# A change to a kernel

A Trainium2 kernel in raw Bass. Each change is traced through the code before it is run; then its result is given, and at the end why.

## The inputs

From the reference program:

~~~python
D_MODEL = 1024
BATCH = 1
SEQ = 1024
DEPTH = 1
DEC_BATCH = 8
DEC_SEQ = 1
PAST_LEN = 2048
PAGE_SIZE = 128
N_HEADS = 8
HEAD_DIM = 64
ATTN_WIDTH = N_HEADS * HEAD_DIM
IDX_HEADS = 4
IDX_DIM = 64
TOPK_MAX = 256
QUERY_BLOCK = 128
ROPE_THETA = 500000.0
ROPE_FRACTION = 4
CHUNK = 128
GMLP_GROUPS = 4
GMLP_WIDTH = D_MODEL // 2
N_GROUPS = 4
EXPERTS_PER_GROUP = 8
EXPERT_DIM = D_MODEL // 4
TOP_K_IN_GROUP = 2
LN_EPS = 1e-5
DEEPNORM_ALPHA = (2 * DEPTH) ** 0.25
DEEPNORM_BETA = (8 * DEPTH) ** -0.25
NEG_INF = -1e30
kernel_name = 'hybrid_dsa_gmlp_hmoe_decode_step'
~~~

The reference program's inputs, by name, type and shape:

~~~text
x_prompt: float32 [1, 1024, 1024]
x_sample: float32 [8, 1, 1024]
cache_k: float32 [160, 128, 8, 64]
cache_v: float32 [160, 128, 8, 64]
cache_kidx: float32 [160, 128, 64]
page_table: int32 [8, 16]
w_in: float32 [1024, 4932]
gate_bias: float32 [2, 1024]
ln_v_g: float32 [512]
ln_v_b: float32 [512]
w_spatial: float32 [4, 128, 128]
b_spatial: float32 [4, 128]
w_branch_a: float32 [512, 1024]
w_branch_b: float32 [512, 1024]
w_o: float32 [1024, 1024]
ln1_g: float32 [1024]
ln1_b: float32 [1024]
w_router_group: float32 [1024, 4]
b_router_group: float32 [4]
w_router_expert: float32 [4, 1024, 8]
b_router_expert: float32 [4, 8]
w_expert_gate: float32 [4, 8, 1024, 256]
w_expert_up: float32 [4, 8, 1024, 256]
w_expert_down: float32 [4, 8, 256, 1024]
ln2_g: float32 [1024]
ln2_b: float32 [1024]
~~~

## The kernel

This version passes the check below. Parts that the changes do not touch are left out, as marked.

~~~python
import math
from contextlib import ExitStack
import numpy as np
import concourse.bass as bass
from concourse import mybir
F32 = mybir.dt.float32
BF16 = mybir.dt.bfloat16
I32 = mybir.dt.int32
U32 = mybir.dt.uint32
ALU = mybir.AluOpType
ACT = mybir.ActivationFunctionType
AX = mybir.AxisListType
P = 128
D = 1024
KC = D // P
SEQ = 1024
N_SAMPLE = 8
NT = SEQ // P
TILES = NT + 1
TOK = TILES * P
HEADS = 8
HD = 64
AW = HEADS * HD
IDX_HEADS = 4
# ... lines 25 to 32 left out
GROUPS = 4
BUFS = 3
TOPK = 256
# ... lines 36 to 41 left out
class Chain:
    def __init__(self, eng, sem, start=0):
        self.eng, self.sem, self.n = eng, sem, start
    def __call__(self, ins, wait=True):
        ins.then_inc(self.sem, 1)
        self.n = self.n + 1
        if wait:
# ... lines 49 to 55 stand in the diff
    with nc.cleanup_on_exit(), ExitStack() as ctx:
        def sb(name, shape, dt=F32):
            return ctx.enter_context(nc.sbuf_tensor(name, shape, dt))
        def sem(name):
            return nc.alloc_semaphore(name)
        ident, wi, score, score_s, x_all, early = (keep[n] for n in ("ident", "wi", "score", "score_s", "x_all", "early"))
        qT, kT, w_uv, w_uv_in = (keep[n] for n in ("qT", "kT", "w_uv", "w_uv_in"))
# ... lines 63 to 70 left out
        zs = z[1][:, 0:AW]
# ... lines 72 to 81 left out
        ps = keep["ps_mixer"]
        TURN, DOT = 2, 4
# ... lines 84 to 89 left out
        few_in, rest_in, const_in, table_in = sem("x_few_in"), sem("x_rest_in"), sem("const_in"), sem("table_in")
# ... lines 91 to 99 left out
        few_out = sem("few_out")
# ... lines 101 to 112 left out
        units = [(t, p) for t in range(TOPK // P, NT) for p in range(IDX_HEADS // 2)]
# ... lines 114 to 120 left out
        def load_pages(eng, i, odd):
            with eng.Fori(0, PAGES) as n:
                page = eng.value_load(table[0:1, bass.ds(n + (odd * PAIRS + i) * PAGES, 1)],
                                      min_val=0, max_val=ins["kidx_pool"].shape[0] - 1)
                eng.dma_start(kidx[i % 2][odd * HD:(odd + 1) * HD, bass.ds(n * P, P)],
                              ins["kidx_pool"][bass.ds(page, 1)]).then_inc((upper_in if odd else lower_in)[i % 2], 16)
# ... lines 127 to 137 left out
        def _(sp):
# ... lines 139 to 141 left out
            sp.dma_start(w[:, 0, 0:2 * AW], ins["w_qkvi"][0, :, 0:2 * AW]).then_inc(w_first_in, 16)
            sp.dma_start(x_all[:, 0, 0:P], ins["x_tiles"][0, :, 0, :]).then_inc(x_first_in, 16)
            for k in range(KC):
# ... lines 145 to 148 left out
                if k == KC - 2:
                    sp.dma_start(rot[:], ins["rot"]).then_inc(const_in, 16)
                    sp.dma_start(ident[:], ins["ident"]).then_inc(const_in, 16)
            load_x(1)
            sp.dma_start(cap[:], ins["causal_cap"]).then_inc(const_in, 16)
# ... lines 154 to 157 left out
            sp.wait_ge(roped, 1)
            sp.dma_start(outs["k_all"][SEQ:, :], zs[FEW:FEW + N_SAMPLE, :]).then_inc(few_out, 16)
# ... lines 160 to 165 stand in the diff
                    sp.wait_ge(acc_full, 1 + 4 * NT)
                    for k in range(KC // 2, KC):
                        sp.dma_start(keep["w_uv"](k), ins["w_uv"][:, k, :]).then_inc(keep["w_uv_in"][k], 16)
                sp.wait_ge(roped, t + 2)
                sp.dma_start(outs["k_all"][t * P:(t + 1) * P, :], z[j][:, AW:2 * AW]).then_inc(stored[j], 16)
                sp.dma_start(outs["kidx_all"][t * P:(t + 1) * P, :], z[j][:, (ROPE_HEADS - 1) * HD:ROPE_HEADS * HD]).then_inc(stored[j], 16)
                sp.wait_ge(acc_read, AFTER_FEW + 5 * t + 5)
                sp.dma_start(outs["v_all"][t * P:(t + 1) * P, :], vb[j][:]).then_inc(stored[j], 16)
# ... lines 174 to 177 left out
                if t == NT - 2:
                    sp.wait_ge(few_scored, 5)
                    for k in range(KC // 2):
# ... lines 181 to 187 stand in the diff
        def _(pe):
            def first_tiles():
                def first_few(k, bs):
                    for b in bs:
                        c0, c1 = cols[b]
                        mm = nc.tensor.matmul(ps[b * FEW:(b + 1) * FEW, FEW_BANK, 0:c1 - c0], x_few[:, k, :], w[:, k, c0:c1],
# ... lines 194 to 196 left out
                def first_rows(k, bs):
                    for b in bs:
                        c0, c1 = cols[b]
# ... lines 200 to 220 left out
            def make(t, g):
# ... lines 222 to 224 left out
                c0, c1 = cols[g]
# ... lines 226 to 245 left out
            def pick():
                pe.wait_ge(turned_read, 1)
                pe.wait_ge(acc_read, AFTER_FEW + 4)
                for h, to in ((h, to) for h in range(IDX_HEADS) for to in (0, HD)):
                    half = (h % 2) * HD
# ... lines 251 to 341 left out
        def _(act):
            def read_first():
# ... lines 344 to 346 left out
                nc.scalar.copy(zs[:, 0:wide], ps[:, FEW_BANK, 0:wide]).then_inc(acc_read, 1)
                for rows in (slice(0, 2 * FEW), slice(3 * FEW, 4 * FEW)):
                    nc.scalar.copy(zs[rows, wide:], ps[rows, FEW_BANK, wide:AW]).then_inc(acc_read, 1)
                act.wait_ge(picked, 1)
                nc.scalar.mul(wi[0:N_SAMPLE, TILES - 1, :], ps[0:N_SAMPLE, WI_BANK, 0:IDX_HEADS],
                              HD ** -0.5 * IDX_HEADS ** -0.5).then_inc(acc_read, 1)
            def read(t, g):
# ... lines 354 to 360 stand in the diff
                if g < 2:
                    nc.scalar.copy(z[t % 2][:, g * AW:(g + 1) * AW], ps[:, bank, :]).then_inc(acc_read, 1)
                elif g == 2:
                    nc.scalar.copy(z[t % 2][:, 2 * AW:ROPE_HEADS * HD],
# ... lines 365 to 367 left out
                else:
                    nc.scalar.copy(vb[t % 2][:], ps[:, bank, :]).then_inc(acc_read, 1)
            def rectify(n):
                width = (units[n][0] + 1) * P
                for e in range(2):
# ... lines 373 to 376 left out
                    banks = ps[:, DOT + 2 * e:DOT + 2 * e + 2, :].rearrange("p b c -> p (b c)")
                    nc.scalar.activation(relu[e][:, 0:width], banks[:, 0:width], ACT.Relu).then_inc(rectified, 1)
            def read_score(c, n):
                act.wait_ge(few_scored, n)
                bank, width = (DOT + c, 512) if c < 4 else (DOT, 1)
                nc.scalar.copy(score_s[:, c * 512:c * 512 + width], ps[0:N_SAMPLE, bank, 0:width]).then_inc(few_read, 1)
# ... lines 383 to 405 left out
        def _(dve):
# ... lines 407 to 440 left out
            def make_diagonals():
# ... lines 442 to 450 left out
                for c in range(QUARTERS):
                    last = nc.vector.tensor_tensor(wi_rows[:, c], ident[0:N_SAMPLE, 0:N_SAMPLE].unsqueeze(2).to_broadcast(spread),
# ... lines 453 to 457 left out
            def sum_heads(n):
# ... lines 459 to 461 left out
                for e in range(2):
# ... lines 463 to 465 left out
                    if p == 0 and e == 0:
                        last = nc.vector.tensor_scalar(s, r, weight, None, ALU.mult)
                    else:
                        dve.wait_ge(summed, u)
                        last = nc.vector.scalar_tensor_tensor(s, r, weight, s, ALU.mult, ALU.add)
# ... lines 471 to 499 left out
def staggered(eng, n, stages, par=2, loop=True):
# ... lines 501 to 505 left out
    whole = (n - deep) // par if loop else 0
    for s in range(deep):
        at(s, s, lambda d: s - d >= 0)
    if whole:
        with eng.Fori(0, whole) as i:
            for j in range(par):
                at(i * par + (deep + j), deep + j, lambda d: True)
    for s in range(deep + whole * par, n + deep):
        at(s, s, lambda d: s - d < n)
# ... lines 515 to 520 stand in the diff
            return ctx.enter_context(nc.sbuf_tensor(name, shape, dt))
        def sem(name):
            return nc.alloc_semaphore(name)
        ident, score, score_s = keep["ident"], keep["score"], keep["score_s"]
# ... lines 525 to 564 left out
        rows_f = sb("rows_f", [P, 2 * N_SAMPLE])
        ps = keep["ps_mixer"]
        U, V, MIX, TURN = (6, FEW_UV_BANK), V_BANK, 2, 3
        FEW_SQUARES, FEW = 5, 32
        LAST = TILES - 1
        SETS = ((4, 5, 6), (7, 0, 1))
        def products(at):
            return (1, 2, 0) if at == 5 else (0, 1, 2)
        const_in, bits_in = sem("c_const_in"), sem("bits_in")
        w_uv_in, v_in = keep["w_uv_in"], sem("v_back_in")
# ... lines 575 to 588 left out
        gates_read = sem("gates_read")
# ... lines 590 to 593 left out
        placed = sem("placed")
        place_turned = sem("place_turned")
# ... lines 596 to 601 stand in the diff
        def _(sp):
            sp.dma_start(bits[:], ins["bits"].to_broadcast([P, 32])).then_inc(bits_in, 16)
            for to, name in ((w_sp[:], "w_spatial_t"), (ln_v[:, 0, :], "ln_v_g"), (ln_v[:, 1, :], "ln_v_b"),
# ... lines 605 to 607 left out
                src = ins[name][:, 0:to.shape[1]] if name == "rank" else ins[name]
                sp.dma_start(to, src.to_broadcast([P, src.shape[1]]) if src.shape[0] == 1 else src).then_inc(const_in, 16)
            sp.dma_start(w_gate[0], ins["w_gate"][0]).then_inc(w_gate_in[0], 16)
            sp.wait_ge(normed, 1)
            sp.dma_start(outs["chunk_v"], vb[0][0:N_SAMPLE, :]).then_inc(chunk_out, 16)
            sp.wait_ge(uv_full, NT * 2)
            sp.dma_start(w_gate[1], ins["w_gate"][1]).then_inc(w_gate_in[1], 16)
            sp.dma_start(keep["v"][:], outs["v_all"][0:SEQ, :].rearrange("(t p) n -> p t n", p=P)).then_inc(v_in, 16)
            def store(blk, j, last):
                for p, (c0, n) in enumerate(PIECES):
                    at = j * 3 + p
                    sp.wait_ge(multiplied, (blk - j) * 3 + at + 1)
                    for which, name in ((1, "merged_b"), (0, "gate_a")):
                        if at == 5 and which == 0:
                            sp.wait_ge(gates_read, (blk - j) * 9 + at * 3 + 9)
# ... lines 623 to 633 left out
            sp.wait_ge(v_in, 16)
        @block.tensor
        def _(pe):
# ... lines 637 to 680 left out
            def make_gates(i, ahead=None):
                for j in range(2):
                    pe.wait_ge(w_gate_in[j], i * 16 + 16)
                    for p, (c0, n) in enumerate(PIECES):
                        at = j * 3 + p
                        for which in products(at):
                            if ahead:
                                ahead(at, which)
                            pe.wait_ge(gates_read, i * 18 + at * 3 + products((at + 4) % 6).index(which) + 1)
                            chunks = KC if which < 2 else GROUPS
# ... lines 691 to 699 left out
            def turn_places():
# ... lines 701 to 704 left out
                nc.tensor.transpose(ps[0:1, MIX, 256:256 + N_SAMPLE], score_s[:, PAST:PAST + 1],
                                    ident[0:N_SAMPLE, 0:N_SAMPLE]).then_inc(place_turned, 1)
            seek_at = {(3, 0): 0, (3, 1): 1, (3, 2): 2, (4, 0): 3, (4, 1): 4, (4, 2): 5, (5, 1): 6, (5, 2): 7}
            def find_rows(at, which):
                if (at, which) == (2, 1):
                    turn_places()
                if (at, which) in seek_at:
                    b = seek_at[at, which]
                    pe.wait_ge(hot_ready, b + 1)
                    for g in range(PAGES):
                        mm = nc.tensor.matmul(ps[:, TURN, b * 4:b * 4 + 4], hot[b % HOTS][:, g, :],
                                              ids_by_half[:, b, g, :, :].rearrange("p half c -> p (half c)"),
# ... lines 717 to 722 stand in the diff
            def read_few():
                for g, to in enumerate((u[0], u[0], vb[0], vb[0])):
                    c = slice(g % 2 * QUARTER, (g % 2 + 1) * QUARTER)
                    nc.scalar.copy(to[0:N_SAMPLE, c], ps[g * FEW:g * FEW + N_SAMPLE, FEW_UV_BANK, 0:QUARTER]).then_inc(few_step, 1)
# ... lines 727 to 735 left out
            def read_uv(i):
# ... lines 737 to 740 left out
                nc.scalar.copy(u[j][:], ps[:, U[t % 2], :]).then_inc(uv_read, 1)
# ... lines 742 to 832 left out
        def _(dve):
# ... lines 834 to 884 left out
            dve.wait_ge(const_in, 16 * N_CONST)
# ... lines 886 to 892 left out
            step(nc.vector.scalar_tensor_tensor(place[:], upper[:], -float(P), turned, ALU.mult, ALU.add), wait=False)
# ... lines 894 to 897 left out
            step(nc.vector.tensor_copy(keep["own_taken"][:], ps[0:1, MIX, 256:256 + N_SAMPLE]))
            dve.sem_inc(hot_used, HOTS)
            with dve.Fori(0, N_SAMPLE // HOTS) as i:
                for j in range(HOTS):
                    b = i * HOTS + j
                    dve.wait_ge(hot_used, b + 1)
                    for g in range(PAGES):
                        last = nc.vector.tensor_scalar(hot[j][:, g, :], rank_b[:], place[:, g, bass.ds(b, 1)], None,
                                                       ALU.is_equal)
                    last.then_inc(hot_ready, 1)
# ... lines 908 to 917 stand in the diff
            return ctx.enter_context(nc.sbuf_tensor(name, shape, dt))
        def sem(name):
            return nc.alloc_semaphore(name)
        ident, qT, kT, v, attnT = (keep[n] for n in ("ident", "qT", "kT", "v", "attnT"))
# ... lines 922 to 930 stand in the diff
        shares = sb("shares", [P, AW])
        product = [sb(f"product{half}", [P, AW]) for half in range(2)]
# ... lines 933 to 938 stand in the diff
        probT_s = sb("probT_s", [P, 2, n_qh + 32 - HEADS])
# ... lines 940 to 946 stand in the diff
        exped = sem("exped")
        turned = sem("turned")
        copied = {"dve": sem("chunk_copied_dve"), "act": sem("chunk_copied_act")}
        weighted = sem("weighted")
        inverted = sem("totals_inverted")
        spread = sem("shares_spread")
# ... lines 953 to 959 stand in the diff
        order = list(reversed(range(NT)))
        units = [(t, hp) for t in order for hp in range(PAIRS)]
# ... lines 962 to 973 stand in the diff
            eng.wait_ge(copied[by[i]], copies[i])
        def k_of(b, half):
            return k_half[b // (N_SAMPLE // 2)][:, 2 * (b % (N_SAMPLE // 2)) + half, :]
        def v_of(b, half):
            return v_sel[:, 2 * b + half, :]
        def wait_for_gates_stored(eng):
            for j in range(2):
                eng.wait_ge(keep["made_out"][j], 32 * KC * 3 // 2)
        block = ctx.enter_context(nc.Block())
        @block.sync
        def _(sp):
# ... lines 985 to 990 stand in the diff
        @block.gpsimd
        def _(pool):
            def gather(to, name, b, half, arrived):
                pool.indirect_dma_start(out=to(b, half), out_offset=None, in_=ins[name],
                                        in_offset=bass.IndirectOffsetOnAxis(ap=rows[:, 2 * b + half:2 * b + half + 1], axis=0)
                                        ).then_inc(arrived, 16)
            def gather_own(to, name, b, arrived):
                pool.indirect_dma_start(out=to(b, 0)[0:2, :], out_offset=None, in_=outs[name],
# ... lines 999 to 1034 stand in the diff
                            mm.then_inc(logits, 1)
            def turn_probs(n, c):
                for e in range(2):
                    i = chunk_of[n, e, c]
# ... lines 1039 to 1042 left out
                    for k in range(pieces(n, c)):
                        mm = nc.tensor.transpose(ps[:, TURN + i % 2, k * P:(k + 1) * P],
                                                 probs[n % 2][:, e, (c + k) * P:(c + k + 1) * P], ident[:])
                    mm.then_inc(turned, 1)
            def weigh(n):
                t, hp = units[n]
                if hp == 0 and n > 0:
                    pe.wait_ge(out_read, order.index(t))
                for c in range(t + 1):
                    for e in range(2):
                        if c % 4 == 0:
                            wait_copied(pe, chunk_of[n, e, c])
# ... lines 1055 to 1059 left out
            def spread_shares(t):
# ... lines 1061 to 1064 left out
                for hp in range(PAIRS):
                    for e in range(2):
                        h = 2 * hp + e
                        mm = nc.tensor.matmul(ps[e * HD:(e + 1) * HD, SHARE, hp * P:(hp + 1) * P],
# ... lines 1069 to 1082 stand in the diff
                    mm = nc.tensor.transpose(ps[0:n_qh, 1, half * P:(half + 1) * P], lg[:, half, :], ident[:])
                mm.then_inc(lg_turned, 1)
            def turn_sample_probs():
                pe.wait_ge(p_ready, 1)
                for half in range(2):
                    mm = nc.tensor.transpose(ps[:, 3, half * n_qh:(half + 1) * n_qh], prob_s[:, half * P:(half + 1) * P],
                                             ident[0:n_qh, 0:n_qh])
# ... lines 1090 to 1096 stand in the diff
                            b = 4 * g + j
                            mm = nc.tensor.matmul(ps[32 * j:32 * (j + 1), 1 + 2 * g, :],
                                                  probT_s[:, half, b * HEADS:b * HEADS + 32],
# ... lines 1100 to 1123 stand in the diff
                    weigh(s - 2)
                    if units[s - 2][1] == PAIRS - 1:
# ... lines 1126 to 1132 stand in the diff
            for k in range(AW // P - 1):
                nc.tensor.matmul(ps[:, FIRST_BANK, 0:width], keep["w_a"][:, k, 0:P], attnT[:, k, c0:c0 + width],
                                 start=(k == 0), stop=False)
        def copy_chunk(eng, copy, who, n, c):
            for e in range(2):
                i = chunk_of[n, e, c]
                if by[i] == who:
# ... lines 1140 to 1143 left out
                    copy(probsT[n % 2][:, e, c * P:c * P + wide],
                         ps[:, TURN + i % 2, 0:wide]).then_inc(copied[who], 1)
        @block.scalar
        def _(act):
            for s in range(LAST):
                if 0 <= s - 1 < N:
                    copy_chunk(act, nc.scalar.copy, "act", s - 1, 0)
                if s < N:
                    t, hp = units[s]
                    for e in range(2):
                        act.wait_ge(masked, 2 * s + e + 1)
                        if hp == 0 and e == 0 and s >= 2 * PAIRS:
                            act.wait_ge(spread, order.index(t) - 1)
                        row = probs[s % 2][:, e, 0:(t + 1) * P]
                        h = 2 * hp + e
                        nc.scalar.activation(row, row, ACT.Exp, bias=low[s % 2][:, e:e + 1], scale=-1.0,
                                             accum_out=total[t % 2][:, h:h + 1]).then_inc(exped, 1)
                if s == EXP_AT:
# ... lines 1162 to 1198 stand in the diff
                dve.wait_ge(lg_ready, N_SAMPLE + 1)
                nc.vector.tensor_scalar(stat_s[:, 1:2], stat_s[:, 0:1], -SCALE, None, ALU.mult).then_inc(lg_ready, 1)
# ... lines 1201 to 1204 left out
            def read_sample_probs():
                dve.wait_ge(p_turned, 1)
                nc.vector.tensor_copy(probT_s[:, :, 0:n_qh],
                                      ps[:, 3, 0:2 * n_qh].rearrange("p (a c) -> p a c", a=2)).then_inc(pT_ready, 1)
            def share_out(t):
                dve.wait_ge(weighted, (order.index(t) + 1) * PAIRS)
                dve.wait_ge(shares_in, order.index(t) + 1)
# ... lines 1212 to 1228 stand in the diff
                    nc.vector.reciprocal(total[t % 2][:], total[t % 2][:]).then_inc(inverted, 1)
                if 0 <= s - 1 < N:
                    copy_chunk(dve, nc.vector.tensor_copy, "dve", s - 1, 0)
# ... lines 1232 to 1253 stand in the diff
F = 256
W_BUFS = 4
# ... lines 1256 to 1263 left out
ROUTER = N_GROUPS + N_EXPERTS
LG_ROWS = P // 2 + ROUTER
def merge_route_and_experts(nc, ins, outs, keep, scratch):
    with nc.cleanup_on_exit(), ExitStack() as ctx:
        def sb(name, shape, dt=F32):
            return ctx.enter_context(nc.sbuf_tensor(name, shape, dt))
        def sem(name):
            return nc.alloc_semaphore(name)
        ident, attnT, logits = keep["ident"], keep["attnT"], keep["router_logits"]
# ... lines 1273 to 1319 left out
        after = FREE + 10 * N_EXPERTS + 2 * ROUTER
# ... lines 1321 to 1328 left out
        ps = keep["ps"]
        w_o_in, w_r_in, const_in = sem("w_o_in"), sem("w_r_in"), sem("m_const_in")
# ... lines 1331 to 1353 left out
        only_ready, own_ready = sem("only_filled_ready"), sem("own_place_ready")
# ... lines 1355 to 1358 left out
        units = [(blk, p) for p in (FIRST_PIECE, 0, 2) for blk in range(KC)]
# ... lines 1360 to 1364 left out
        ROUTED, RANKS, TURNED = 2, 5, (6, 7)
        FOLD_AT, FOLD0 = 16, 256
        TURN_AT, ROUTE_AT, LOGITS_AT, RANK_AT = 2, 4, 6, 12
# ... lines 1368 to 1764 left out
def gather_rows(pool, scratch, rows, tokens, e, arrived, tiles=TILES):
# ... lines 1766 to 1770 left out
        def sem(name):
            return nc.alloc_semaphore(f"{tag}_{name}")
        ident, w_gu, w_dn = (keep[n] for n in ("ident", "w_gate_up", "w_down"))
# ... lines 1774 to 1776 left out
        rows, ln1_t = keep["e_rows"], keep["ln1_t"]
# ... lines 1778 to 2004 left out
        def sem(name):
            return nc.alloc_semaphore(f"{tag}_{name}")
        ident, weights, h, ln2, minus_half = (keep[n] for n in ("ident", "weights", "h_rows", "ln2", "minus_half2"))
# ... lines 2008 to 2153 left out
def finish_again(nc, ins, outs, keep, scratch):
    with nc.cleanup_on_exit(), ExitStack() as ctx:
        def sb(name, shape, dt=F32):
            return ctx.enter_context(nc.sbuf_tensor(f"again_{name}", shape, dt))
        ps = keep["ps"]
        last = Finish(nc, outs, keep, scratch, sb, "again", ps, keep["e_rows"])
# ... lines 2160 to 2163 left out
        def _(sp):
# ... lines 2165 to 2168 left out
            for which, name in enumerate(("ln1_g", "ln1_b")):
                sp.dma_start(ln1[which], ins[name].to_broadcast([P, D])).then_inc(h_in, 16)
# ... lines 2171 to 2200 left out
def build(nc, ins, outs, scratch):
    with ExitStack() as whole:
# ... lines 2203 to 2208 stand in the diff
            for name, shape, dt in (("wi", [P, TILES, IDX_HEADS], F32), ("own_taken", [1, N_SAMPLE], F32),
                                    ("rows", [P, 2 * N_SAMPLE], U32), ("qT", [P, AW // P, SEQ + N_SAMPLE], F32),
                                    ("kT", [P, AW // P, SEQ + N_SAMPLE], F32)):
                keep[name] = sb(name, shape, dt, ctx=mixer)
            keep["score"] = [None] * (TOPK // P) + [sb(f"score{t}", [P, (t + 1) * P], ctx=mixer)
# ... lines 2214 to 2220 stand in the diff
                def w_uv(k):
                    home = early if k < KC // 2 else front
# ... lines 2223 to 2233 stand in the diff
        keep["w_gate_up"].append(keep["w_a"][:].rearrange("p a n -> p (a n)").rearrange("p (k n) -> p k n", k=KC))
        keep["w_down"] = [sb(f"w_down{j}", [P, F // P, D], side="right") for j in range(W_AHEAD - 1)]
        keep["w_down"].append(keep["gates"][:, 0:F // P * D].rearrange("p (k n) -> p k n", n=D))
        keep["w_gu_in"], keep["w_dn_in"] = ([whole.enter_context(nc.semaphore(f"{n}_expert{j}")) for j in range(W_BUFS)]
# ... lines 2238 to 2244 left out
        keep["rows_in"] = [whole.enter_context(nc.semaphore(f"e_rows_in{j}")) for j in range(2)]
# ... lines 2246 to 2251 left out
        for tag in ("first", "again"):
            keep[f"{tag}_y_out"] = whole.enter_context(nc.semaphore(f"{tag}_y_out"))
        keep["f_const_in"] = whole.enter_context(nc.semaphore("f_const_in"))
# ... lines 2255 to 2261 left out
def layout(inp):
# ... lines 2263 to 2311 left out
    tile, half, q = stored_at(number // P), number % P // (P // 2), number % (P // 2)
# ... lines 2313 to 2317 left out
def kernel(**inputs):
# ... lines 2319 to 2322 left out
    ins = {k: nc.dram_tensor(f"in_{k}", list(v.shape), mybir.dt.from_np(v.dtype), kind="ExternalInput").ap()
           for k, v in arrays.items()}
    shapes = {"y_all": [SEQ + N_SAMPLE, D], "k_all": [SEQ + N_SAMPLE, AW], "v_all": [SEQ + N_SAMPLE, AW],
              "kidx_all": [SEQ + N_SAMPLE, HD],
# ... lines 2327 to 2333 stand in the diff
    r = run_bass_kernel_spmd(nc, [{f"in_{k}": v for k, v in arrays.items()}], core_ids=[0]).results[0]
    y = np.asarray(r["out_y_all"])
    k, v, ki = (np.asarray(r[f"out_{n}"]) for n in ("k_all", "v_all", "kidx_all"))
    s = slice(SEQ, SEQ + N_SAMPLE)
    return (y[:SEQ].reshape(1, SEQ, D), y[s].reshape(N_SAMPLE, 1, D),
            k[:SEQ].reshape(1, SEQ, HEADS, HD), v[:SEQ].reshape(1, SEQ, HEADS, HD), ki[:SEQ].reshape(1, SEQ, HD),
            k[s].reshape(N_SAMPLE, 1, HEADS, HD), v[s].reshape(N_SAMPLE, 1, HEADS, HD),
            ki[s].reshape(N_SAMPLE, 1, HD), np.asarray(r["out_chunk_v"]).reshape(N_SAMPLE, 1, GW))
~~~

## The check

Each version is built for the chip and then run in the instruction-level simulator with its race detector on. The run must end, and the outputs must be finite and agree with the reference within bounds. A version can fail by a data race, a semaphore race, a deadlock, NaN or inf, wrong values, a read of memory that it has not written, or a refusal by the build. The simulator fills memory that was never written with NaN and refuses most reads of bytes that still belong to an earlier tile.

## Change 1, to the kernel above

~~~diff
--- before.py
+++ after.py
@@ -49,7 +49,7 @@
             self.eng.wait_ge(self.sem, self.n)
 FEW_UV_BANK, QUARTER = 0, GW // 2
 V_BANK = 1
-def project_and_score(nc, ins, outs, keep):
+def project_and_score(nc, ins, outs, keep, scratch):
     BH = N_SAMPLE * IDX_HEADS
     PAIRS = N_SAMPLE // 2
     FEW = 32
@@ -160,6 +160,7 @@
             sp.dma_start(outs["kidx_all"][SEQ:, :],
                          zs[2 * FEW:2 * FEW + N_SAMPLE, IDX_HEADS * HD:(IDX_HEADS + 1) * HD]).then_inc(few_out, 16)
             sp.dma_start(outs["v_all"][SEQ:, :], zs[3 * FEW:3 * FEW + N_SAMPLE, :]).then_inc(few_out, 16)
+            sp.dma_start(scratch["q_few"], zs[0:N_SAMPLE, :]).then_inc(few_out, 16)
             for t in range(NT):
                 j = t % 2
                 if t == NT - 1:
@@ -181,7 +182,7 @@
                         sp.dma_start(keep["w_uv"](k), ins["w_uv"][:, k, :]).then_inc(early_in, 16)
             for j in range(2):
                 sp.wait_ge(stored[j], 48 * NT // 2)
-            sp.wait_ge(few_out, 48)
+            sp.wait_ge(few_out, 64)
             sp.wait_ge(rest_in, 16)
             sp.wait_ge(early_in, 16 * KC // 2)
         @block.tensor
@@ -354,7 +355,7 @@
                 bank = FIRST_BANKS[g] if t == 0 else g % 2
                 act.wait_ge(acc_full, 1 + 4 * t + g + 1)
                 if g == 0 and t == 1:
-                    act.wait_ge(few_out, 48)
+                    act.wait_ge(few_out, 64)
                     act.wait_ge(turned_full, 1)
                 if g == 0 and t >= 2:
                     act.wait_ge(stored[t % 2], 48 * (t // 2))
@@ -515,6 +516,7 @@
 PIECE = (SEQ + N_SAMPLE) // 3
 PIECES = [(n * PIECE, PIECE) for n in range(3)]
 FIRST_PIECE, FIRST_BANK = 1, 3
+FIRST_LOGITS = (4, 2)
 def choose_keys_and_gate(nc, ins, outs, keep, scratch):
     with nc.cleanup_on_exit(), ExitStack() as ctx:
         def sb(name, shape, dt=F32):
@@ -596,6 +598,7 @@
         hot_ready = sem("hot_ready")
         hot_used = sem("hot_used")
         idle = [sem(f"idle{n}") for n in range(3)]
+        found_read = sem("found_read")
         block = ctx.enter_context(nc.Block())
         N_CONST = 11
         @block.sync
@@ -717,6 +720,14 @@
                                               start=(g == 0), stop=(g == PAGES - 1))
                     mm.then_inc(hot_used, 1)
             make_gates(KC // 2 - 1, ahead=find_rows)
+            pe.wait_ge(gates_read, 6 + (KC // 2 - 1) * 18 + 15)
+            pe.wait_ge(found_read, 1)
+            for c in range(2):
+                for e in range(2):
+                    mm = nc.tensor.matmul(ps[:, FIRST_LOGITS[e] + c, :], keep["qT"][e * HD:(e + 1) * HD, 0, (NT - 1) * P:NT * P],
+                                          keep["kT"][e * HD:(e + 1) * HD, 0, c * 512:(c + 1) * 512], start=True, stop=True)
+                    if c == 1:
+                        mm.then_inc(keep["first_logits"], 1)
         @block.scalar
         def _(act):
             act.sem_inc(gates_read, 6)
@@ -908,10 +919,11 @@
             dve.wait_ge(hot_used, N_SAMPLE + HOTS)
             step(nc.vector.tensor_copy(found[:], ps[:, TURN, 0:4 * N_SAMPLE].rearrange("p (n c) -> p n c", c=2)))
             step(nc.vector.scalar_tensor_tensor(rows_f[:], found[:, :, 0], float(P), found[:, :, 1], ALU.mult, ALU.add))
-            step(nc.vector.tensor_copy(keep["rows"][:], rows_f[:]))
+            nc.vector.tensor_copy(keep["rows"][:], rows_f[:]).then_inc(found_read, 1)
 def attend(nc, ins, outs, keep, scratch):
     SCALE = HD ** -0.5
     PAIRS = HEADS // 2
+    Q_AHEAD = 4
     n_qh = N_SAMPLE * HEADS
     with nc.cleanup_on_exit(), ExitStack() as ctx:
         def sb(name, shape, dt=F32):
@@ -922,9 +934,9 @@
         masks = keep["score"]
         own_taken, rows = keep["own_taken"], keep["rows"]
         k_half = [keep["w_a"][:].rearrange("p a (b n) -> p (a b) n", n=AW), sb("k_sel", [P, N_SAMPLE, AW])[:]]
+        probs = [sb(f"probs{j}", [P, 2, SEQ]) for j in range(2)]
         v_sel = sb("v_sel", [P, 2 * N_SAMPLE, AW])
         first = sb("first_masks", [P, 3 * P])
-        probs = [sb(f"probs{j}", [P, 2, SEQ]) for j in range(2)]
         probsT = [sb(f"probsT{j}", [P, 2, SEQ]) for j in range(2)]
         low = [sb(f"low{j}", [P, 2]) for j in range(2)]
         total = [sb(f"total{j}", [P, HEADS]) for j in range(2)]
@@ -933,6 +945,7 @@
         own_f = sb("own_f", [1, N_SAMPLE])
         own_b = sb("own_b", [1, N_SAMPLE], I32)
         own_row = sb("own_row", [2, N_SAMPLE], U32)
+        q_rows = [sb(f"q_rows{j}", [P, AW]) for j in range(Q_AHEAD)]
         lg = sb("lg", [P, 2, n_qh])
         prob_s = sb("prob_s", [n_qh, TOPK])
         stat_s = sb("stat_s", [n_qh, 4])
@@ -940,7 +953,7 @@
         ps = keep["ps"]
         TURN, OUT, SHARE = 4, 6, 7
         const_in, own_in, w_a_in = sem("a_const_in"), sem("own_in"), sem("w_a_in")
-        k_in, v_in = sem("k_sel_in"), sem("v_sel_in")
+        k_in, v_in = ([sem(f"{n}_sel_in{b}") for b in range(N_SAMPLE)] for n in "kv")
         own_ready = sem("own_ready")
         logits = sem("logits")
         masked = sem("masked")
@@ -953,7 +966,7 @@
         shares_in = sem("shares_copied")
         out_read = sem("attn_out_read")
         dve_step = sem("a_dve_step")
-        q_spread = sem("q_spread")
+        q_in = [sem(f"q_rows_in{j}") for j in range(Q_AHEAD)]
         lg_ready = sem("lg_ready")
         lg_turned, s_exped, p_ready, p_turned, pT_ready, s_out, s_copied, s_turned = (
             sem(n) for n in ("lg_turned", "s_exped", "p_ready", "p_turned", "pT_ready", "s_out", "s_copied", "s_turned"))
@@ -962,12 +975,14 @@
         N = len(units)
         LAST = N + 2
         narrow = order.index(3) * PAIRS
-        query_at = {narrow + 2 + b: b for b in range(N_SAMPLE)}
-        MAX_AT, EXP_AT, PROBS_AT, TURN_AT, WEIGH_AT = (max(query_at) + n for n in (1, 2, 3, 4, 5))
+        query_at = {narrow - 2 * N_SAMPLE + 4 + n: (n // 2, n % 2) for n in range(2 * N_SAMPLE)}
+        MAX_AT, EXP_AT, PROBS_AT, TURN_AT, WEIGH_AT, COPY_AT, OUT_AT = (max(query_at) + 2 + n for n in range(7))
         chunks = [(n, e, c) for n, (t, hp) in enumerate(units) for c in range(0, t + 1, 4) for e in range(2)]
         chunk_of = {key: i for i, key in enumerate(chunks)}
         by = ["act" if c == 0 and (units[n][0] >= 4 or e == 0) else "dve" for n, e, c in chunks]
         copies = [by[:i + 1].count(by[i]) for i in range(len(chunks))]
+        def bank_of(n, e):
+            return (FIRST_LOGITS, (0, OUT))[n][e] if n < 2 else 2 * e
         def pieces(n, c):
             return min(4, units[n][0] + 1 - c)
         def wait_copied(eng, i):
@@ -985,6 +1000,11 @@
             wait_for_gates_stored(sp)
             sp.dma_start(first[:], ins["first_masks"]).then_inc(const_in, 16)
             sp.dma_start(own_b[:], ins["rank"][:, 0:N_SAMPLE]).then_inc(own_in, 16)
+            for b in range(N_SAMPLE):
+                if b >= Q_AHEAD:
+                    sp.wait_ge(lg_ready, b - Q_AHEAD + 1)
+                sp.dma_start(q_rows[b % Q_AHEAD][:], scratch["q_few"][b:b + 1, :].to_broadcast([P, AW])
+                             ).then_inc(q_in[b % Q_AHEAD], 16)
             sp.wait_ge(lg_ready, N_SAMPLE // 2)
             sp.dma_start(keep["w_a"][:], ins["w_a"]).then_inc(w_a_in, 16)
             sp.wait_ge(w_a_in, 16)
@@ -999,36 +1019,31 @@
                                         in_offset=bass.IndirectOffsetOnAxis(ap=own_row[:, b:b + 1], axis=0),
                                         bounds_check=SEQ + N_SAMPLE - 1, oob_is_err=False).then_inc(arrived, 16)
             wait_for_gates_stored(pool)
-            def wait_for_turn(n):
-                wait_copied(pool, chunk_of[n, 1, units[n][0] // 4 * 4])
+            def gather_all(to, cache, new, arrived):
+                for n in range(N_SAMPLE + 1):
+                    if n < N_SAMPLE:
+                        for half in range(2):
+                            gather(to, cache, n, half, arrived[n])
+                    if n >= 1:
+                        pool.wait_ge(own_ready, 1)
+                        pool.wait_ge(arrived[n - 1], 32)
+                        gather_own(to, new, n - 1, arrived[n - 1])
+            gather_all(k_of, "cache_k", "k_all", k_in)
+            gather_all(v_of, "cache_v", "v_all", v_in)
             for b in range(N_SAMPLE):
-                wait_for_turn(b)
-                for half in range(2):
-                    gather(k_of, "cache_k", b, half, k_in)
-            pool.wait_ge(own_ready, 1)
-            pool.wait_ge(k_in, 32 * N_SAMPLE)
-            for b in range(N_SAMPLE):
-                wait_for_turn(N_SAMPLE + b)
-                gather_own(k_of, "k_all", b, k_in)
-                gather(v_of, "cache_v", b, 0, v_in)
-            pool.wait_ge(v_in, 16 * N_SAMPLE)
-            for b in range(N_SAMPLE):
-                wait_for_turn(2 * N_SAMPLE + b)
-                gather(v_of, "cache_v", b, 1, v_in)
-                gather_own(v_of, "v_all", b, v_in)
-            pool.wait_ge(k_in, 48 * N_SAMPLE)
-            pool.wait_ge(v_in, 48 * N_SAMPLE)
+                pool.wait_ge(k_in[b], 48)
+                pool.wait_ge(v_in[b], 48)
         @block.tensor
         def _(pe):
             def make_logits(n):
                 t, hp = units[n]
-                if n >= 1:
+                if n >= 2:
                     pe.wait_ge(masked, 2 * n)
                 width = (t + 1) * P
                 for c in range(0, width, 512):
                     c1 = min(width, c + 512)
                     for e in range(2):
-                        mm = nc.tensor.matmul(ps[:, 2 * e + c // 512, 0:c1 - c],
+                        mm = nc.tensor.matmul(ps[:, bank_of(n, e) + c // 512, 0:c1 - c],
                                               qT[e * HD:(e + 1) * HD, hp, t * P:(t + 1) * P],
                                               kT[e * HD:(e + 1) * HD, hp, c:c1], start=True, stop=True)
                         if c1 == width:
@@ -1069,14 +1084,6 @@
                                               total[t % 2][:, h:h + 1].to_broadcast([P, HD]), ident[:],
                                               start=True, stop=True)
                 mm.then_inc(spread, 1)
-            def spread_query(b):
-                if b >= 2:
-                    pe.wait_ge(lg_ready, b - 1)
-                for k in range(AW // P):
-                    mm = nc.tensor.matmul(ps[:, 1 + 2 * (b % 2), k * P:(k + 1) * P],
-                                          qT[:, k, SEQ + b:SEQ + b + 1].to_broadcast([P, P]), ident[:],
-                                          start=True, stop=True)
-                mm.then_inc(q_spread, 1)
             def turn_sample_logits():
                 pe.wait_ge(lg_ready, N_SAMPLE)
                 for half in range(2):
@@ -1090,7 +1097,8 @@
                 mm.then_inc(p_turned, 1)
             def weigh_sample():
                 pe.wait_ge(pT_ready, 1)
-                pe.wait_ge(v_in, 48 * N_SAMPLE)
+                for arrived in v_in:
+                    pe.wait_ge(arrived, 48)
                 for g in range(2):
                     for half in range(2):
                         for j in range(4):
@@ -1100,24 +1108,22 @@
                                                   v_sel[:, 2 * b + half, :], start=(half == 0), stop=(half == 1))
                     mm.then_inc(s_out, 1)
             def turn_sample_out():
-                wait_copied(pe, len(chunks) - 2)
-                wait_copied(pe, len(chunks) - 1)
                 for g in range(2):
                     pe.wait_ge(s_copied, g + 1)
                     for k in range(AW // P):
-                        mm = nc.tensor.transpose(ps[:, TURN + g, k * P:(k + 1) * P], product[g][:, k * P:(k + 1) * P], ident[:])
+                        mm = nc.tensor.transpose(ps[:, 1 + 2 * g, k * P:(k + 1) * P], product[g][:, k * P:(k + 1) * P], ident[:])
                     mm.then_inc(s_turned, 1)
             for s in range(LAST):
-                if s < N:
+                if 1 <= s < N:
                     make_logits(s)
-                if s in query_at:
-                    spread_query(query_at[s])
                 if s == MAX_AT:
                     turn_sample_logits()
                 if s == TURN_AT:
                     turn_sample_probs()
                 if s == WEIGH_AT:
                     weigh_sample()
+                if s == OUT_AT:
+                    turn_sample_out()
                 if 0 <= s - 1 < N:
                     turn_probs(s - 1, 0)
                 if s >= 2:
@@ -1126,7 +1132,6 @@
                         spread_shares(units[s - 2][0])
                 if 0 <= s - 1 < N and units[s - 1][0] >= 4:
                     turn_probs(s - 1, 4)
-            turn_sample_out()
             pe.wait_ge(w_a_in, 16)
             pe.wait_ge(out_read, NT)
             c0, width = PIECES[FIRST_PIECE]
@@ -1162,37 +1167,36 @@
                     act.wait_ge(lg_ready, N_SAMPLE + 2)
                     nc.scalar.activation(prob_s[:], ps[0:n_qh, 1, 0:TOPK], ACT.Exp, bias=stat_s[:, 1:2],
                                          scale=SCALE, accum_out=stat_s[:, 2:3]).then_inc(s_exped, 1)
+                if s == COPY_AT:
+                    for g in range(2):
+                        act.wait_ge(s_out, g + 1)
+                        nc.scalar.copy(product[g][:], ps[:, 1 + 2 * g, :]).then_inc(s_copied, 1)
                 if s >= 2 and units[s - 2][1] == PAIRS - 1:
                     at = order.index(units[s - 2][0])
                     act.wait_ge(spread, at + 1)
                     if at >= 1:
                         act.wait_ge(out_read, at)
                     nc.scalar.copy(shares[:], ps[:, SHARE, :]).then_inc(shares_in, 1)
-            for g in range(2):
-                act.wait_ge(s_out, g + 1)
-                nc.scalar.copy(product[g][:], ps[:, 1 + 2 * g, :]).then_inc(s_copied, 1)
         @block.vector
         def _(dve):
             step = Chain(dve, dve_step)
-            wait_for_gates_stored(dve)
-            step(nc.vector.memset(own_row[:], 1 << 20))
-            step(nc.vector.tensor_scalar(own_f[:], own_taken[:], -float(1 << 20), float((1 << 20) + SEQ - 1), ALU.mult, ALU.add))
-            step(nc.vector.memset(probT_s[:, :, n_qh:], 0.0), wait=False)
-            dve.wait_ge(own_in, 16)
-            nc.vector.tensor_tensor(own_row[0:1, :], own_f[:], own_b[:], ALU.add).then_inc(own_ready, 1)
-            dve.wait_ge(const_in, 16)
-            def sample_logits(b):
-                if b == 0:
-                    dve.wait_ge(k_in, 48 * N_SAMPLE)
-                dve.wait_ge(q_spread, b + 1)
-                for half in range(2):
-                    step(nc.vector.tensor_tensor(product[half][:], k_of(b, half),
-                                                 ps[:, 1 + 2 * (b % 2), :], ALU.mult))
-                    last = nc.vector.tensor_reduce(lg[:, half, b * HEADS:(b + 1) * HEADS],
-                                                   product[half][:].rearrange("p (h d) -> p h d", d=HD), AX.X, ALU.add)
-                    if half == 0:
-                        step(last)
-                last.then_inc(lg_ready, 1)
+            def make_own_rows():
+                step(nc.vector.memset(own_row[:], 1 << 20))
+                step(nc.vector.tensor_scalar(own_f[:], own_taken[:], -float(1 << 20), float((1 << 20) + SEQ - 1), ALU.mult, ALU.add))
+                step(nc.vector.memset(probT_s[:, :, n_qh:], 0.0), wait=False)
+                dve.wait_ge(own_in, 16)
+                nc.vector.tensor_tensor(own_row[0:1, :], own_f[:], own_b[:], ALU.add).then_inc(own_ready, 1)
+            def sample_logits(b, half):
+                if half == 0:
+                    dve.wait_ge(k_in[b], 48)
+                    dve.wait_ge(q_in[b % Q_AHEAD], 16 * (b // Q_AHEAD + 1))
+                step(nc.vector.tensor_tensor(product[half][:], k_of(b, half), q_rows[b % Q_AHEAD][:], ALU.mult))
+                last = nc.vector.tensor_reduce(lg[:, half, b * HEADS:(b + 1) * HEADS],
+                                               product[half][:].rearrange("p (h d) -> p h d", d=HD), AX.X, ALU.add)
+                if half == 0:
+                    step(last)
+                else:
+                    last.then_inc(lg_ready, 1)
             def sample_maximum():
                 dve.wait_ge(lg_turned, 1)
                 nc.vector.tensor_reduce(stat_s[:, 0:1], ps[0:n_qh, 1, 0:TOPK], AX.X, ALU.max).then_inc(lg_ready, 1)
@@ -1212,17 +1216,33 @@
                 nc.vector.tensor_tensor(attnT[:, :, t * P:(t + 1) * P],
                                         ps[:, OUT, :].rearrange("p (k q) -> p k q", q=P),
                                         shares[:].rearrange("p (k q) -> p k q", q=P), ALU.mult).then_inc(out_read, 1)
+            def read_sample_out():
+                for g in range(2):
+                    dve.wait_ge(s_turned, g + 1)
+                    for k in range(AW // P):
+                        for odd in range(2):
+                            q0 = odd * HD
+                            mine = ps[q0:q0 + HD, 1 + 2 * g, k * P:(k + 1) * P].rearrange("p (j h) -> p j h", h=32)
+                            nc.vector.tensor_copy(attnT[q0:q0 + HD, k, SEQ + 4 * g:SEQ + 4 * (g + 1)], mine[:, :, 2 * k + odd])
             for s in range(LAST):
                 if s < N:
                     t, hp = units[s]
                     mask = masks[t][:] if t >= TOPK // P else first[:, t * P:t * P + (t + 1) * P]
+                    if t == TOPK // P - 1 and hp == 0:
+                        dve.wait_ge(const_in, 16)
                     for e in range(2):
-                        banks = ps[:, 2 * e:2 * e + 2, :].rearrange("p b c -> p (b c)")[:, 0:(t + 1) * P]
-                        dve.wait_ge(logits, 2 * s + e + 1)
+                        b0 = bank_of(s, e)
+                        banks = ps[:, b0:b0 + 2, :].rearrange("p b c -> p (b c)")[:, 0:(t + 1) * P]
+                        if s == 0:
+                            dve.wait_ge(keep["first_logits"], e + 1)
+                        else:
+                            dve.wait_ge(logits, 2 * s + e - 1)
                         if s >= 2:
                             dve.wait_ge(turned, chunk_of[s - 2, e, units[s - 2][0] // 4 * 4] + 1)
                         nc.vector.tensor_tensor_reduce(probs[s % 2][:, e, 0:(t + 1) * P], banks, mask, -SCALE, 3.0e38, ALU.add,
                                                        ALU.min, low[s % 2][:, e:e + 1]).then_inc(masked, 1)
+                if s == 0:
+                    make_own_rows()
                 if 1 <= s <= N and units[s - 1][1] == PAIRS - 1:
                     t = units[s - 1][0]
                     dve.wait_ge(exped, 2 * s)
@@ -1232,22 +1252,17 @@
                     if units[s - 1][0] >= 4:
                         copy_chunk(dve, nc.vector.tensor_copy, "dve", s - 1, 4)
                 if s in query_at:
-                    sample_logits(query_at[s])
+                    sample_logits(*query_at[s])
                 if s == MAX_AT:
                     sample_maximum()
                 if s == PROBS_AT:
                     sample_probs()
                 if s == TURN_AT:
                     read_sample_probs()
+                if s == OUT_AT:
+                    read_sample_out()
                 if s >= 2 and units[s - 2][1] == PAIRS - 1:
                     share_out(units[s - 2][0])
-            for g in range(2):
-                dve.wait_ge(s_turned, g + 1)
-                for k in range(AW // P):
-                    for odd in range(2):
-                        q0 = odd * HD
-                        mine = ps[q0:q0 + HD, TURN + g, k * P:(k + 1) * P].rearrange("p (j h) -> p j h", h=32)
-                        nc.vector.tensor_copy(attnT[q0:q0 + HD, k, SEQ + 4 * g:SEQ + 4 * (g + 1)], mine[:, :, 2 * k + odd])
 N_EXPERTS = 32
 N_GROUPS = 4
 PER_GROUP = N_EXPERTS // N_GROUPS
@@ -2203,6 +2218,8 @@
         def sb(name, shape, dt=F32, side="left", ctx=whole):
             return ctx.enter_context(nc.sbuf_tensor(name, shape, dt, side=side))
         keep = {"ident": sb("ident", [P, P])}
+        keep["ps"] = keep["ps_mixer"] = whole.enter_context(nc.psum_tensor("ps", [P, 8, 512], F32))
+        keep["first_logits"] = whole.enter_context(nc.semaphore("first_logits"))
         with ExitStack() as mixer:
             early = sb("early", [P, 2 * PAST], ctx=mixer)
             keep["early"], keep["v"] = early, early[:].rearrange("p (t n) -> p t n", n=AW)
@@ -2214,7 +2231,6 @@
                                                     for t in range(TOPK // P, NT)]
             keep["score_s"] = sb("score_s", [N_SAMPLE, PAST + 1], ctx=mixer)
             with nc.sbuf_tensor("x_all", [P, KC, SEQ + N_SAMPLE], F32, side="right") as keep["x_all"], \
-                    nc.psum_tensor("ps_mixer", [P, 8, 512], F32) as keep["ps_mixer"], \
                     nc.sbuf_tensor("front", [P, KC * W_QKVI], F32) as front:
                 keep["front"] = front
                 keep["w_uv_in"] = [whole.enter_context(nc.semaphore(f"w_uv_in{k}")) for k in range(KC)]
@@ -2223,11 +2239,10 @@
                     return home[:, k % (KC // 2) * 2 * GW:(k % (KC // 2) + 1) * 2 * GW]
                 keep["w_uv"] = w_uv
                 keep["made_out"] = [whole.enter_context(nc.semaphore(f"made_out{j}")) for j in range(2)]
-                project_and_score(nc, ins, outs, keep)
+                project_and_score(nc, ins, outs, keep, scratch)
                 choose_keys_and_gate(nc, ins, outs, keep, scratch)
             keep["attnT"] = sb("attnT", [P, AW // P, SEQ + N_SAMPLE], side="right")
             keep["w_a"] = sb("w_a", [P, AW // P, D], side="right")
-            keep["ps"] = whole.enter_context(nc.psum_tensor("ps", [P, 8, 512], F32))
             attend(nc, ins, outs, keep, scratch)
         keep["gates"] = sb("gates", [P, 3 * 2 * PIECE])
         keep["w_gate_up"] = [sb(f"w_gate_up{j}", [P, KC, 2 * F], side="right") for j in range(W_AHEAD - 1)]
@@ -2327,7 +2342,7 @@
               "chunk_v": [N_SAMPLE, GW]}
     outs = {k: nc.dram_tensor(f"out_{k}", v, F32, kind="ExternalOutput").ap() for k, v in shapes.items()}
     shapes = {"gate_a": [KC, P, SEQ + N_SAMPLE], "merged_b": [KC, P, SEQ + N_SAMPLE]}
-    shapes |= {"z": [TILES, P // 2, 2, D], "pair_out": [TILES, 2, P // 2, 2, D]}
+    shapes |= {"q_few": [N_SAMPLE, AW], "z": [TILES, P // 2, 2, D], "pair_out": [TILES, 2, P // 2, 2, D]}
     scratch = {k: nc.dram_tensor(k, v, F32, kind="Internal").ap() for k, v in shapes.items()}
     scratch["list_of"] = nc.dram_tensor("list_of", [SLOTS, 1], U32, kind="Internal").ap()
     build(nc, ins, outs, scratch)
~~~

### Trace

1. Hunks in diff order.
 - `project_and_score` gains `scratch`; a fourth `few_out` DMA stores `zs[0:N_SAMPLE, :]` to `q_few`; two waits go 48 to 64.
 - `choose_keys_and_gate`: `FIRST_LOGITS = (4, 2)`, semaphore `found_read`, and four matmuls into banks 4, 5, 2, 3 that raise `first_logits`. The `rows` copy now raises `found_read`.
 - `attend`: `probs` is allocated before `v_sel`; four `q_rows` buffers; per-sample `k_in`, `v_in`; `q_in[4]`; new stage numbers; `bank_of`.
 - SP loads `q_rows`; Pool gathers lose their turns; PE loses `spread_query` and unit 0; sample copies move into the loop; DVE loses its opening gate wait.
 - `build`: one whole-kernel PSUM tensor and semaphore `first_logits`; scratch gains `q_few`.

2. `few_out`. The DMAs give 16·4 = 64, and SP and ACT both wait for 64. ACT's wait at `g == 0 and t == 1` precedes its overwrite of `z[1]`, which `zs` views. Source rows 0..7 hold column group 0 (queries), as rows 32.. hold keys. The store follows `sp.wait_ge(roped, 1)`, the wait that covers the key rows. The rope code is left out. SP waits for 64 before its later `q_few` reads, so the DRAM read after write is closed.

3. Early matmuls: are banks 4, 5, 2, 3 free? `SETS` puts at=4 on 4, 5, 6 and at=5 on 7, 0, 1. `gates_read` starts at 6, three per `at`, 18 per i. After i=3, at=4 it is 6+54+15 = 75, exactly the added wait. Banks 4, 5 are therefore read; the three outstanding reads are on 7, 0, 1.
 Banks 2 (`MIX`) and 3 (`TURN`) are read on DVE in chained steps before the `rows` copy. `found_read` comes after that, so both are covered. DVE needs `hot_used`, which PE raises inside `make_gates`, before this wait: no cycle.

4. `step` was dropped from the `rows` copy. Can Pool gather from unfinished `rows`? PE waits for the completion increment `found_read` before leaving its block, so the copy precedes PE's exit. The input `rows_f` was a waiting step.

5. Operands and counts of the early logits. K is 64 rows at partition 0 or 64, N = 512, one bank each. Different row tiles go to different banks (4, 5 against 2, 3), as the Trainium skill's PSUM page requires. Increments: e=0 gives 1, e=1 gives 2, and DVE at s=0 waits e+1. PE makes units 1 to N-1, so unit s ends at 2(s-1)+e+1 = 2s+e-1, matching the new wait.

6. Bank reuse at the start of `attend`. Unit 0 has 4, 5 and 2, 3; unit 1 has 0, 1 and 6, 7, written without a wait. The last gate reads of 7, 0, 1 belong to the previous block. The old code likewise opened on banks 0..3 with no visible wait, but the block's exit code is not printed; no printed line shows a hazard.
 - `turn_probs(0, 0)` writes bank 4 and then 5. Its opening waits are left out. It must follow `exped`, which follows the mask reads of 4, 5.
 - `make_logits(2)` waits `masked` 4 before banks 0..3; that also precedes `weigh(0)` in bank 6 and later shares in 7. Closed for both units.

7. Stages: narrow = 4·4 = 16, so queries run at s = 4..19 as (0,0), (0,1), ... (7,1). MAX 21, EXP 22, PROBS 23, TURN 24, WEIGH 25, COPY 26, OUT 27; LAST is 34. From s=16, t ≤ 3, so logits use only banks 0 and 2. Banks 1 and 3 are free for samples.
 - s=21: PE waits `lg_ready` 8, reached by DVE at s=19. DVE then needs earlier PE turns, earlier ACT work, SP's `q_rows` loads and Pool data: no cycle.
 - s=25: `pT_ready` follows the reads of banks 1 and 3.
 - s=26: ACT copies after `s_out`; `product` was last read before `lg_ready` 8, which ACT passed through 10.
 - s=27: transposes reuse bank 1 or 3 after `s_copied` g+1. ACT s=26 needs PE s ≤ 26 only. DVE reads after `s_turned`. The removed `wait_copied` pair guarded banks 4, 5, no longer used here.

8. `q_rows`. b=0..3 load at once; b=4 reuses slot 0 after `lg_ready` 1, that is after sample 0's last reduction. `q_in[0]` goes 16, then 32; its second DMA is issued after the first wait has passed. `w_a` is overwritten after `lg_ready` 4, once samples 0..3 are consumed from `k_half[0]`.

9. Gathers. For each sample two DMAs give 32; Pool waits 32, then the own-row gather gives 48. No other sample shares the semaphore. `own_ready` comes from DVE at s=0, whose only new dependency is the early logits; the wait for SP's `own_in` was there before. PE waits on every `v_in` at 48. No cycle appears.

10. Space in `attend`, bytes per partition. Mixer with ident: 512+16384+144+32+64+16512+16512+16896+8196 = 75252. Right side: 16512+16384 = 32896. Local: k_sel 16384, probs 16384, v_sel 32768, first 1536, probsT 16384, low and total 80, shares 2048, product 4096, own buffers 96, q_rows 8192, lg 512, prob_s 1024, stat 16, probT_s 704 = 100224. Total 208372, against about 208 KiB (about 212,800). Padding of a few dozen small tensors stays inside the spare of about 4,400.

11. DVE no longer calls `wait_for_gates_stored`. Can its early writes hit gate data still being stored? SP and Pool keep the wait, covering `first`, `own_b`, `q_rows`, k and v. Unguarded are `probs`, `low`, ACT's `total` and `probsT`, the memsets of `own_row`, `probT_s`, and the write of `own_f`. Later DVE work follows `own_in`, which SP issued after its gate wait. `probs` now lies 16..32 KiB above the start of the old `front`, formerly about 50..66 KiB. `v_sel` and `first`, both guarded, fill the bytes to 67072. The gate staging buffers' declaration is left out, so overlap with `low` or `probsT` cannot be shown. It remains the open risk.

12. `first` moved its wait to `t == 1 and hp == 0`, its first use, since t ≥ 2 reads `masks`. In `make_own_rows` chained waits separate `own_f` from its reader. The `probT_s` memset is covered by the next step's cumulative wait in `sample_logits`. Its zero tail is disjoint from the columns written later.

13. Weighing: counts, banks and slots all close. The riskiest new access is the early matmul into bank 3, closed by `pe.wait_ge(found_read, 1)`. The removed gate wait is the remaining exposure, a data race if staging lies under the unguarded buffers; no printed line places it there. The forecast is a pass.

Verdict before the run: it passes the check (chance of passing: 72 in 100).

### Result

The version passed the check. It also gave the right result on a Trainium2 chip.

## Why change 1 passed

A near version failed with a semaphore race:

~~~text
SemaphoreRace: DVE (I-5280) waits for semaphore $114 k_sel_in0 >= 48, which can be met by Pool (I-3659) (incremented it to 16), Pool (I-3662) (incremented it to 32), Pool (I-3673) (incremented it to 48) and also by Pool (I-3659) (incremented it to 16), Pool (I-3662) (incremented it to 32), Pool (I-3673) (incremented it to 48), Pool (I-3676) (incremented it to 64), Pool (I-3679) (incremented it to 80), Pool (I-3695) (incremented it to 96), Pool (I-3698) (incremented it to 112), Pool (I-3701) (incremented it to 128), Pool (I-3723) (incremented it to 176): on hardware the wait may pass after either.
~~~

From that version to this one:

~~~diff
--- before.py
+++ after.py
@@ -954,5 +954,5 @@
         TURN, OUT, SHARE = 4, 6, 7
         const_in, own_in, w_a_in = sem("a_const_in"), sem("own_in"), sem("w_a_in")
-        k_in, v_in = ([sem(f"{n}_sel_in{j}") for j in range(2)] for n in "kv")
+        k_in, v_in = ([sem(f"{n}_sel_in{b}") for b in range(N_SAMPLE)] for n in "kv")
         own_ready = sem("own_ready")
         logits = sem("logits")
@@ -1024,15 +1024,14 @@
                     if n < N_SAMPLE:
                         for half in range(2):
-                            gather(to, cache, n, half, arrived[n % 2])
+                            gather(to, cache, n, half, arrived[n])
                     if n >= 1:
-                        b = n - 1
                         pool.wait_ge(own_ready, 1)
-                        pool.wait_ge(arrived[b % 2], 48 * (b // 2) + 32)
-                        gather_own(to, new, b, arrived[b % 2])
+                        pool.wait_ge(arrived[n - 1], 32)
+                        gather_own(to, new, n - 1, arrived[n - 1])
             gather_all(k_of, "cache_k", "k_all", k_in)
             gather_all(v_of, "cache_v", "v_all", v_in)
-            for j in range(2):
-                pool.wait_ge(k_in[j], 24 * N_SAMPLE)
-                pool.wait_ge(v_in[j], 24 * N_SAMPLE)
+            for b in range(N_SAMPLE):
+                pool.wait_ge(k_in[b], 48)
+                pool.wait_ge(v_in[b], 48)
         @block.tensor
         def _(pe):
@@ -1099,6 +1098,6 @@
             def weigh_sample():
                 pe.wait_ge(pT_ready, 1)
-                for j in range(2):
-                    pe.wait_ge(v_in[j], 24 * N_SAMPLE)
+                for arrived in v_in:
+                    pe.wait_ge(arrived, 48)
                 for g in range(2):
                     for half in range(2):
@@ -1190,5 +1189,5 @@
             def sample_logits(b, half):
                 if half == 0:
-                    dve.wait_ge(k_in[b % 2], 48 * (b // 2 + 1))
+                    dve.wait_ge(k_in[b], 48)
                     dve.wait_ge(q_in[b % Q_AHEAD], 16 * (b // Q_AHEAD + 1))
                 step(nc.vector.tensor_tensor(product[half][:], k_of(b, half), q_rows[b % Q_AHEAD][:], ALU.mult))
~~~

The fragile place is the arrival count of one sample's key rows. Sample 0 needs three Pool gathers: two cache halves, then `gather_own`, issued only after `pool.wait_ge(arrived[n - 1], 32)`. DVE reads the rows after `dve.wait_ge(k_in[b], 48)`. With `sem(f"{n}_sel_in{b}") for b in range(N_SAMPLE)`, exactly three DMAs ever raise that semaphore, 3·16 = 48, so 48 means all three have landed. Pool's 32 can be met only by the two halves, because the own-row gather is not yet issued.

In the near version `arrived[n % 2]` put samples 0, 2, 4 and 6 on `k_sel_in0`. After issuing sample 0's own gather (likely I-3673), Pool issued sample 2's halves (likely I-3676 and I-3679) with no wait for that gather. Increments from those halves could fill the count to 48 while the own row was still in flight. The message says the wait "may pass after either".

The message shows the fault and the Trainium skill's DMA page states the rule: DMAs in flight that share a semaphore can make a threshold ambiguous, and each in-flight slot needs its own. `v_in` had the same sharing and got the same cure. The message does not name that half: PE waited there for the full 24·8 = 192 on each semaphore, which only all twelve DMAs can reach.

The trace in hindsight. Step 9 decided it: "No other sample shares the semaphore" is what the near version lacked; its thresholds for sample 0 were the same 32 and 48. The counts recompute: gate reads 75, stages 21 to 27, space 208372 bytes.

Steps 2, 6 and 11 rested partly on left-out lines: the rope code, the waits that open `turn_probs` and the block's exit, and the gate staging buffers' declaration. Step 11 kept the removed DVE gate wait as an open doubt. The simulator reported no race there, and the chip run gave the right result, so no fault showed; the address layout itself remains unprinted.

To carry over. When a change lets gathers for the next sample start before the previous sample's last gather has landed, check that no later DMA can raise the semaphore to the earlier sample's threshold; a semaphore per sample closes it.
